# A change to a kernel

A Trainium2 kernel in raw Bass. Each change is traced through the code before it is run; then its result is given, and at the end why.

## The inputs

From the reference program:

~~~python
D_MODEL = 2048
BATCH = 1
SEQ = 128
DEPTH = 2
DEC_BATCH = 1
DEC_SEQ = 128
PAST_LEN = 128
GRID_W = 64
HEAD_DIM = 64
BLK = 128
A_HEADS = 8
A_KV_HEADS = 2
A_GROUP = A_HEADS // A_KV_HEADS
WIN = 128
DIFF_HEADS = 4
DIFF_V_DIM = 2 * HEAD_DIM
NA_HEADS = 8
NA_ROWS = 8
NA_COLS = 16
F_GROUPS = 4
F_GROUP_W = 128
N_BRANCH = 4
BR_W = A_HEADS * HEAD_DIM
IN_W = A_HEADS * HEAD_DIM + 2 * A_KV_HEADS * HEAD_DIM + 2 * DIFF_HEADS * 2 * HEAD_DIM + DIFF_HEADS * DIFF_V_DIM + 3 * NA_HEADS * HEAD_DIM + F_GROUPS * F_GROUP_W
N_GROUPS = 4
EXP_PER_GROUP = 4
N_EXPERTS = N_GROUPS * EXP_PER_GROUP
TOP_K = 2
D_EXPERT = 256
ROPE_BASE = 10000.0
EPS = 1e-6
NEG = -1e30
kernel_name = 'hybrid_diffusion_prefix_trunk_step'
F32 = jnp.float32
_drawn_inputs = setup_inputs
def setup_inputs(seed: int = 0) -> dict:
    key = jax.random.key(seed)
    ks = iter(jax.random.split(key, 40))
    def nrm(shape, scale=1.0):
        return jax.random.normal(next(ks), shape, F32) * scale
    D = D_MODEL
    return {
        'x_prompt': nrm((BATCH, SEQ, D)),
        'x_sample': nrm((DEC_BATCH, DEC_SEQ, D)),
        'cache_attn_k': nrm((DEC_BATCH, DEPTH, PAST_LEN, A_KV_HEADS, HEAD_DIM)),
        'cache_attn_v': nrm((DEC_BATCH, DEPTH, PAST_LEN, A_KV_HEADS, HEAD_DIM)),
        'cache_diff_k': nrm((DEC_BATCH, DEPTH, PAST_LEN, DIFF_HEADS, 2, HEAD_DIM)),
        'cache_diff_v': nrm((DEC_BATCH, DEPTH, PAST_LEN, DIFF_HEADS, DIFF_V_DIM)),
        'cache_na_k': nrm((DEC_BATCH, DEPTH, PAST_LEN, NA_HEADS, HEAD_DIM)),
        'cache_na_v': nrm((DEC_BATCH, DEPTH, PAST_LEN, NA_HEADS, HEAD_DIM)),
        'c': nrm((DEC_BATCH, D)),
        'c_ctx': nrm((D,)),
        'w_mod': nrm((DEPTH, D, 6 * D), D ** -0.5),
        'b_mod': nrm((DEPTH, 6 * D), 0.01),
        'norm1_g': 1.0 + nrm((DEPTH, D), 0.05),
        'w_in': nrm((DEPTH, D, IN_W), D ** -0.5),
        'attn_sink': nrm((DEPTH, A_HEADS)),
        'diff_lambda': nrm((DEPTH, 4, HEAD_DIM), 0.1),
        'diff_sub_g': 1.0 + nrm((DEPTH, DIFF_V_DIM), 0.05),
        'na_rpb': nrm((DEPTH, NA_HEADS, 2 * NA_ROWS - 1, 2 * NA_COLS - 1), 0.1),
        'w_branch': nrm((DEPTH, N_BRANCH, BR_W, D), BR_W ** -0.5),
        'w_gate': nrm((DEPTH, D, N_BRANCH * D), D ** -0.5),
        'b_gate': nrm((DEPTH, N_BRANCH * D), 0.01),
        'w_out': nrm((DEPTH, D, D), D ** -0.5),
        'norm2_g': 1.0 + nrm((DEPTH, D), 0.05),
        'w_router_group': nrm((DEPTH, D, N_GROUPS), D ** -0.5),
        'b_router_group': nrm((DEPTH, N_GROUPS), 0.01),
        'w_router_expert': nrm((DEPTH, D, N_EXPERTS), D ** -0.5),
        'b_router_expert': nrm((DEPTH, N_EXPERTS), 0.01),
        'w_exp_gate': nrm((DEPTH, N_EXPERTS, D, D_EXPERT), D ** -0.5),
        'w_exp_up': nrm((DEPTH, N_EXPERTS, D, D_EXPERT), D ** -0.5),
        'w_exp_down': nrm((DEPTH, N_EXPERTS, D_EXPERT, D), D_EXPERT ** -0.5),
        'final_g': 1.0 + nrm((D,), 0.05),
    }
def setup_inputs(seed=0):
    import zlib
    import numpy as np
    out = dict(_drawn_inputs(seed))
    spreads = {}
    factors = {'b_gate': 3.48,
     'b_router_group': 3.093,
     'attn_sink': 8.0,
     'na_rpb': 2.879,
     'b_router_expert': 3.01}
    for name, (base, spread) in spreads.items():
        noise = np.random.default_rng([zlib.crc32(name.encode()), seed]).standard_normal(out[name].shape)
        drawn = base * np.exp(spread * noise) if base else spread * noise
        out[name] = __import__('jax').numpy.asarray(drawn.astype(out[name].dtype))
    for name, factor in factors.items():
        out[name] = (out[name] * factor).astype(out[name].dtype)
    return out
~~~

## The kernel

This version passes the check below. Parts that the changes do not touch are left out, as marked.

~~~python
import math
from contextlib import ExitStack
import numpy as np
import concourse.bass as bass
from concourse import mybir
F32 = mybir.dt.float32
F32R = mybir.dt.float32r
U32 = mybir.dt.uint32
I32 = mybir.dt.int32
ALU = mybir.AluOpType
ACT = mybir.ActivationFunctionType
AX = mybir.AxisListType
P = 128
TILES = 2
PROMPT, SAMPLE = 0, 1
COLS = 512
KB = 4
# ... lines 18 to 20 left out
HALF = 2
HALVES = KB // HALF
HD = 64
EPS = 1e-6
GRID_W = 64
NA_ROWS, NA_COLS = 8, 16
PAD_W = 128
def need(engine, semaphore, count):
    if not (isinstance(count, int) and count <= 0):
        engine.wait_ge(semaphore, count)
class Cursor:
    def __init__(self):
        self.at = {}
        self.loop = None
        self.first = False
    def next(self, name):
        k = self.at.get(name, 0)
        self.at[name] = k + 1
        if self.loop is None:
            return k
        register, first, start, rates = self.loop
        return (register - first) * rates.get(name, 0) + k
    def done(self, name):
        k = self.next(name)
        self.at[name] -= 1
        return k
# ... lines 47 to 68 left out
def shape_constants():
# ... lines 70 to 77 left out
    ident = np.eye(P, dtype=np.float32)
    back = t // GRID_W * GRID_W + GRID_W - 1 - t % GRID_W
# ... lines 80 to 97 left out
    places, at = {}, 0
# ... lines 99 to 102 left out
def trunk(nc, io, places, sizes):
    D = io["x_prompt"].shape[2]
    DEPTH = io["attn_sink"].shape[0]
    NK = D // P
    NE, DE, IN_W = sizes
    NCH = D // COLS
    MODS = 6 * D // COLS
    UPC = NK // KB
    FIRST = 2 * D // COLS
    def mod_stage(l, stage):
        spans = {"fourier": [(l, MODS - 4, MODS - 3)], "attention": [(l, MODS - 3, MODS)]}
        if l + 1 < DEPTH:
            spans = {"fourier": [(l, MODS - 4, MODS - 2)], "attention": [(l, MODS - 2, MODS), (l + 1, 0, 4)],
                     "norm": [(l + 1, 4, FIRST)]}
        return [(m, c) for m, a, b in spans.get(stage, []) for c in range(a, b)]
# ... lines 118 to 120 left out
    STORES = 1 + 2 * NCH
    STAGES = ("fourier", "attention", "norm", "turn back")
    MOD_ORDER = [(0, c) for c in range(FIRST)] + [m for l in range(DEPTH) for s in STAGES for m in mod_stage(l, s)]
    A_H, B_H, C_H = 8, 4, 8
    AQ, AK, AV, BQ, BK, BV, CQ, CK, CV, FF = 0, 512, 640, 768, 1280, 1792, 2304, 2816, 3328, 3840
    IN_CHUNKS = IN_W // COLS
    IN_REST = IN_W - IN_CHUNKS * COLS
    GROUP_N = 4
# ... lines 129 to 134 stand in the diff
    with ExitStack() as ctx:
        spot = [(nc.sbuf_base + 31) // 32 * 32]
        def place(name, shape, dtype=F32, at=None):
            size = 4 * int(np.prod(shape[1:]))
            where = spot[0] if at is None else at
            t = nc.alloc_sbuf_tensor_at(name, shape, dtype, offset=where)
            if at is None:
                spot[0] += (size + 31) // 32 * 32
            return t
# ... lines 144 to 148 left out
        in_high = place("in_high", [P, NK, TILES, P], F32R)
        in_low = place("in_low", [P, NK, TILES, P], F32R)
        by_slot = place("by_slot", [P, NK, 2 * P], at=spot[0] - 32768)
        by_token_t = place("by_token_t", [P, NK, TILES, P], at=spot[0] - 16384)
        win_high = place("win_high", [P, NK, P], F32R, at=spot[0] - 16384)
        win_low = place("win_low", [P, NK, P], F32R, at=spot[0] - 8192)
        region = spot[0]
# ... lines 156 to 163 left out
        gate_mod_w = [place(f"gate_mod_w{i}", [P, KB, COLS], at=a) for i, a in enumerate((region + 32768, mix + 8192))]
        gate_mod_acc = place("gate_mod_acc", [P, 2, 2, COLS], at=mix)
        spot[0] += 4 * TILES * D
        hid_high = place("hid_high", [P, NE * 2, TILES, P], F32R, at=region)
        hid_low = place("hid_low", [P, NE * 2, TILES, P], F32R, at=region + 4 * NE * 2 * TILES * P)
        gate_row = place("gate_row", [P, TILES, D], at=mix)
        mixer_row = place("mixer_row", [P, TILES, D], at=region + 40960)
        merged_t_high = place("merged_t_high", [P, KB, TILES, P], F32R, at=region + 57344)
        merged_t_low = place("merged_t_low", [P, KB, TILES, P], F32R, at=region + 61440)
# ... lines 173 to 178 stand in the diff
        ones_at = spot[0] - 8192
        sig = place("sig", [P, TILES, COLS], at=spot[0] - 8192)
# ... lines 181 to 194 left out
        mod = place("mod", [P, 2, MODS * 4, 2])
        gains = place("gains", [P, 2 * DEPTH, NK])
        scale_t = place("scale_t", [P, NK, TILES])
# ... lines 198 to 219 left out
        sum_sq, rstd = small[:, 0:2], small[:, 2:4]
# ... lines 221 to 233 left out
        ident, mirror, mask = constant("ident"), constant("mirror"), constant("mask")
        fourier = constant("fourier")
        one = constant("which")[:, 1:2]
# ... lines 237 to 242 stand in the diff
        raw_in = [sem(f"raw_in{i}") for i in range(RAW_SLOTS)]
        high_ready, unit_used = sem("high_ready"), sem("unit_used")
        low_ready = [sem(f"low_ready{i}") for i in range(RAW_SLOTS)]
        chunk_read, gate_ready = sem("chunk_read"), sem("gate_ready")
        mod_in = [sem(f"mod_in{i}") for i in range(MOD_SLOTS)]
        dense_in = [sem(f"dense_in{i}") for i in range(2)]
        dense_used, dense_summed, dense_stored = sem("dense_used"), sem("dense_summed"), sem("dense_stored")
        mod_used, mod_copied, mod_turned, mod_stored = sem("mod_used"), sem("mod_copied"), sem("mod_turned"), sem("mod_stored")
        hid_turned, hid_high_ready, hid_stored = sem("hid_turned"), sem("hid_high_ready"), sem("hid_stored")
        start_in, start_turned, cond_sig, cond_ready = sem("start_in"), sem("start_turned"), sem("cond_sig"), sem("cond_ready")
# ... lines 253 to 258 stand in the diff
        cache_a_in, cache_bc_in, hankel_in, lam_in_s, router_in = sem("cache_a_in"), sem("cache_bc_in"), sem("hankel_in"), sem("lam_in_s"), sem("router_in")
        lam_sum_ready, lam_exp_ready = sem("lam_sum_ready"), sem("lam_exp_ready")
        hankel_ready = sem("hankel_ready")
        f_first, f_copied, f_second = sem("f_first"), sem("f_copied"), sem("f_second")
        qk_turned, qk_ready = sem("qk_turned"), sem("qk_ready")
        scored, top_ready, exp_ready, weights_ready = sem("scored"), sem("top_ready"), sem("exp_ready"), sem("weights_ready")
        p_turned, p_ready, pv_done, out_high, out_low = sem("p_turned"), sem("p_ready"), sem("pv_done"), sem("out_high"), sem("out_low")
        sub_squares, sub_mean, sub_root, sub_ready, sub_turned = sem("sub_squares"), sem("sub_mean"), sem("sub_root"), sem("sub_ready"), sem("sub_turned")
        row_cols_ready, rows_turned, rows_copied, rows_out, rows_in = sem("row_cols_ready"), sem("rows_turned"), sem("rows_copied"), sem("rows_out"), sem("rows_in")
        merged_turned, merged_high, merged_low = sem("merged_turned"), sem("merged_high"), sem("merged_low")
        routed, route_top, route_exp, comb_ready = sem("routed"), sem("route_top"), sem("route_exp"), sem("comb_ready")
        ones_ready = sem("ones_ready")
        final_in, gain_applied, prompt_scaled, sample_scaled = sem("final_in"), sem("gain_applied"), sem("prompt_scaled"), sem("sample_scaled")
        out_stored, cache_stored = sem("out_stored"), sem("cache_stored")
        x_ready = sem("x_ready")
        numbers_in, keys_ready, keys_spread, sort_ready = sem("numbers_in"), sem("keys_ready"), sem("keys_spread"), sem("sort_ready")
        unsort_turned, unsort_ready, comb_sorted = sem("unsort_turned"), sem("unsort_ready"), sem("comb_sorted")
        back_turned, back_copied = sem("back_turned"), sem("back_copied")
        sort_summed, slots_high, slots_low = sem("sort_summed"), sem("slots_high"), sem("slots_low")
        slots_kept = sem("slots_kept")
        windows_ready, window_high, window_low = sem("windows_ready"), sem("window_high"), sem("window_low")
        out_sorted_high, out_back, added = sem("out_sorted_high"), sem("out_back"), sem("added")
# ... lines 281 to 310 left out
        def _(sp):
# ... lines 312 to 459 left out
            for h in range(2):
                cols = slice(h * D // 2, (h + 1) * D // 2)
# ... lines 462 to 467 left out
        def _(act):
# ... lines 469 to 489 left out
            def split_early(half):
                if half == 0:
                    act.wait_ge(raw_in[at.parity("unit", RAW_SLOTS)], at.done(f"in{at.parity('unit', RAW_SLOTS)}") * 16 + 16)
                slot, part, u = at.parity("unit", RAW_SLOTS), at.parity("unit", SPLIT_SLOTS), at.done("unit")
                act.wait_ge(unit_used, (u - SPLIT_SLOTS) * HALVES + half + 1)
                ks = slice(half * HALF, (half + 1) * HALF)
                act.activation(high_w[:, part, ks, :], raw_w[:, slot, ks, :], ACT.Copy).then_inc(high_ready, 1)
                if half == HALVES - 1:
                    at.next("unit")
                    at.next(f"in{slot}")
            def mods_done():
                act.wait_ge(mod_used, mods_done.units)
            mods_done.units = UPC * FIRST
            def sum_squares(part):
                cols = slice((part + 1) * COLS if part else 0, (part + 2) * COLS)
                for t in range(TILES):
                    act.activation(square[:, t, cols], x[:, t, cols], ACT.Square, accum_out=parts_sq[:, t, part:part + 1]).then_inc(squares, 1)
            def modulate_quarter(l, g):
                act.wait_ge(scales_ready, KB * l + g + 1)
                for t in range(TILES):
# ... lines 510 to 512 left out
                    for k in range(KB):
                        kk = g * KB + k
                        done = act.activation(full[:, t, k * P:(k + 1) * P], turn_banks[t][:, k * P:(k + 1) * P], ACT.Identity,
                                              bias=mod[:, l, kk, t:t + 1], scale=scale_t[:, kk, t:t + 1])
# ... lines 517 to 525 left out
            for l in range(DEPTH):
# ... lines 527 to 588 left out
                def copy_qk(j):
# ... lines 590 to 592 left out
                    for i in range(TURNS[j]):
                        n = min(4, n_blocks(b, t) - 4 * i)
                        act.wait_ge(qk_turned, at.next("qk") + 1)
                        act.activation(qk_t[:, j % 2, 4 * i:4 * i + n, :],
                                       turn_banks[i % 2][:, 0:n * P].rearrange("p (k n) -> p k n", n=P), ACT.Copy,
                                       scale=HD ** -0.5 if i == 0 else 1.0).then_inc(qk_ready, 1)
                def exps(G):
# ... lines 600 to 606 left out
                    for r in range(4):
                        bank, c = score_row(G, r, t)
                        k = 4 * (G % 2) + r
                        done = act.activation(e_buf[:, G % 2, r * w:(r + 1) * w], bank[:, c:c + w], ACT.Exp,
                                              bias=neg_top[:, k:k + 1], accum_out=esum[:, k:k + 1])
# ... lines 612 to 667 left out
                def gates(n):
                    for b in range(4):
                        for j in range(UPC):
                            if b == 0 and j == 2:
# ... lines 672 to 674 left out
                                act.activation(bg_split[:, :], bg_raw[:, :], ACT.Copy).then_inc(bg_high, 1)
# ... lines 676 to 689 left out
                def merged_copies():
                    for t in range(TILES):
                        act.wait_ge(merged_turned, at.next("merged") + 1)
                        act.activation(merged_t_high[:, :, t, :], turn_banks[t][:, :].rearrange("p (k n) -> p k n", n=P), ACT.Copy).then_inc(merged_high, 1)
# ... lines 694 to 697 left out
                at.rounds(act, NCH, gates, W_OUT_SLOTS | {"chunk": NCH, "merged": TILES})
# ... lines 699 to 702 left out
                split_high()
                at.at["chunk"] += NCH
# ... lines 705 to 733 stand in the diff
                    for h in range(2):
                        act.activation(unsort[:, 2 * h:2 * h + 2, :, :].rearrange("p g t n -> p (g t n)"), turn_banks[h][:, :], ACT.Copy).then_inc(unsort_ready, 1)
                    act.activation(unsort_rest[:, :, :].rearrange("p t n -> p (t n)"), mod_bank[:, 0:TILES * P], ACT.Copy).then_inc(unsort_ready, 1)
                def gate_values(pair, after):
                    act.wait_ge(unit_used, (at.done("unit") - after) * HALVES)
                    need(act, chunk_read, at.done("chunk") - 1)
# ... lines 740 to 742 left out
                def hid_copy(e):
                    act.wait_ge(hid_turned, at.next("hid") + 1)
                    act.activation(hid_high[:, :, :, :].rearrange("p k t n -> p (k t n)")[:, bass.ds(e * 512, 512)],
                                   turn_banks[hid_copy.bank][:, :], ACT.Copy).then_inc(hid_high_ready, 1)
                def window_piece(j, first):
                    at.next("window")
                    if first is not None:
                        act.wait_ge(unit_used, (at.done("unit") - UPC + 1) * HALVES)
                        ks = slice(j * KB, (j + 1) * KB)
                        act.activation(win_high[:, ks, :], by_slot[:, ks, bass.ds(first, P)], ACT.Copy).then_inc(window_high, 1)
# ... lines 753 to 809 left out
            for h in range(2):
                cols = slice(h * D // 2, (h + 1) * D // 2)
                act.wait_ge(gain_applied, 1)
                act.activation(gained[:, SAMPLE, cols], gained[:, SAMPLE, cols], ACT.Copy,
                               scale=rstd[:, SAMPLE:SAMPLE + 1]).then_inc(sample_scaled, 1)
        @block.vector
        def _(dve):
# ... lines 817 to 850 left out
            def split_early(half):
                slot, part, u = at.parity("unit", RAW_SLOTS), at.parity("unit", SPLIT_SLOTS), at.done("unit")
                dve.wait_ge(high_ready, u * HALVES + half + 1)
                ks = slice(half * HALF, (half + 1) * HALF)
                dve.tensor_tensor(low_w[:, part, ks, :], raw_w[:, slot, ks, :], high_w[:, part, ks, :].bitcast(F32),
                                  ALU.subtract).then_inc(low_ready[slot], 1)
                if half == HALVES - 1:
                    at.next("unit")
# ... lines 859 to 863 left out
            def mod_store(layer, c):
# ... lines 865 to 867 left out
                dve.tensor_tensor(own, own, mod_bank[:, 0:8].rearrange("p (k w) -> p k w", w=2), ALU.add).then_inc(mod_stored, 1)
            def mod_step(units):
                for unit in range(max(units, 1)):
                    if at.done("mod_store") < at.done("mod_copy"):
                        mod_store(*MOD_ORDER[at.done("mod_store")])
                    if units:
                        at.at["mod_unit"] = at.done("mod_unit") + 1
                    if at.done("mod_unit") // UPC > at.done("mod_copy"):
                        mod_copy()
            def root_mean_square():
# ... lines 878 to 881 left out
                dve.tensor_scalar(sum_sq, sum_sq, 1.0 / D, EPS, ALU.mult, ALU.add).then_inc(mean_ready, 1)
                dve.wait_ge(root_ready, n + 1)
# ... lines 884 to 887 left out
            def scaled_quarters():
                for g in range(KB):
                    for t in range(TILES):
                        cols = slice(g * COLS, (g + 1) * COLS)
                        dve.tensor_scalar(normed[:, t, cols], x[:, t, cols], rstd[:, t:t + 1], None, ALU.mult).then_inc(quarter_scaled, 1)
            def low_quarter(l, g):
                for t in range(TILES):
                    dve.wait_ge(norm_high, 2 * KB * l + TILES * g + t + 1)
# ... lines 896 to 923 stand in the diff
            dve.tensor_copy(mod[:, :, :, :].rearrange("p l k w -> p (l k) w"),
                            mod_bank[:, 32:32 + DEPTH * MODS * 4].unsqueeze(2).broadcast_to([P, DEPTH * MODS * 4, 2]))
            dve.tensor_copy(gains[:, :, :].rearrange("p l k -> p (l k)"), mod_bank[:, 224:224 + 4 * NK])
            dve.tensor_tensor(cond[:, :, 0:2].rearrange("p k w -> p w k"),
                              mod_bank[:, 0:2 * NK].rearrange("p (w k) -> p w k", w=2),
                              sig[:, 0, 0:2 * NK].rearrange("p (w k) -> p w k", w=2), ALU.mult).then_inc(cond_ready, 1)
# ... lines 930 to 942 left out
            for l in range(DEPTH):
# ... lines 944 to 948 left out
                def w_in_pair(i):
                    unit_rows(i)
                    for d in range(DENSE):
                        slot = at.parity("dense", 2)
                        def products(k):
# ... lines 954 to 1017 left out
                def tops(G):
# ... lines 1019 to 1021 left out
                    for h in range(2):
                        bank, _ = score_row(G, h, t)
# ... lines 1024 to 1084 left out
                def merge(pair, b, n, after):
# ... lines 1086 to 1091 left out
                    cols = bass.ds(n * COLS, COLS)
# ... lines 1093 to 1102 left out
                def add_to_x(m, after):
# ... lines 1104 to 1107 left out
                    cols = slice(m * COLS, (m + 1) * COLS)
# ... lines 1109 to 1117 left out
                def unit_products(e, u):
                    c, j = e // UPC, e % UPC
                    slot = e % 2
                    def products(h):
# ... lines 1122 to 1175 left out
                gate_mod_store(1, NCH - 1)
# ... lines 1177 to 1179 left out
                add_to_x(1, 2)
                add_to_x(2, 1)
# ... lines 1182 to 1190 stand in the diff
                dve.drain()
                def best(cols):
                    for t in range(TILES):
                        dve.max(picked[:, t, :], route[:, t, cols])
                    dve.drain()
                    for t in range(TILES):
                        dve.max_index(picked_at[:, t, :], picked[:, t, :], route[:, t, cols])
# ... lines 1198 to 1200 left out
                dve.tensor_scalar(route[:, :, 41:42], picked[:, :, 0:1], -1.0, None, ALU.mult).then_inc(route_top, 1)
# ... lines 1202 to 1257 left out
                for t in range(TILES):
                    dve.tensor_scalar(comb[:, t, :], constant("which"), route[:, t, 44:45], route[:, t, 46:47], ALU.is_equal, ALU.mult)
                    dve.tensor_scalar(route[:, t, 48:64], constant("which"), route[:, t, 45:46], route[:, t, 47:48], ALU.is_equal, ALU.mult)
                dve.drain()
                dve.tensor_tensor(comb[:, :, :], comb[:, :, :], route[:, :, 48:64], ALU.add).then_inc(comb_ready, 1)
                for t in range(TILES):
# ... lines 1264 to 1277 stand in the diff
                    dve.tensor_copy(comb[:, :, :].rearrange("p t e -> p (t e)"), banks[4][:, 0:TILES * NE])
                    dve.drain()
                def hidden(pair, e):
                    n = at.next("hidden")
                    dve.wait_ge(gate_ready, n + 1)
                    need(dve, hid_turned, n)
# ... lines 1284 to 1287 left out
                def hid_rest(e, bank):
                    dve.wait_ge(hid_high_ready, at.next("hid") + 1)
                    cols = bass.ds(e * 512, 512)
# ... lines 1291 to 1341 left out
                def add_back(n, out):
                    dve.drain()
                    dve.wait_ge(out_back, at.next("add_back") * GROUP_N + GROUP_N)
                    cols = bass.ds(n * COLS, COLS)
# ... lines 1346 to 1376 left out
            for h in range(2):
                cols = slice(h * D // 2, (h + 1) * D // 2)
                dve.tensor_scalar(gained[:, PROMPT, cols], gained[:, PROMPT, cols], rstd[:, PROMPT:PROMPT + 1], None, ALU.mult).then_inc(prompt_scaled, 1)
        @block.tensor
        def _(pe):
            at = Cursor()
            def chunk(highs, lows, first_block, blocks, width=COLS, bias=None, before=None):
                pair = at.parity("chunk", 2)
                need(pe, chunk_read, at.next("chunk") - 1)
                for j in range(blocks // KB):
# ... lines 1387 to 1391 left out
                    for k in range(KB):
                        if k % HALF == 0:
                            pe.wait_ge(low_ready[slot], u * HALVES + k // HALF + 1)
                        kk = first_block + j * KB + k
# ... lines 1396 to 1406 left out
            def mod_units(units):
# ... lines 1408 to 1422 left out
            def mod_step(units):
                for unit in range(max(units, 1)):
                    if at.done("mod_unit") // UPC > at.done("mod_turn"):
                        mod_turn()
                    if units:
                        mod_units(1)
            def dense_sums(out, acc, chunks, count):
                need(pe, dense_stored, at.next("dense_sum") - 1)
# ... lines 1431 to 1434 left out
                            i = (d * 4 + k) * 2 + w
                            done = pe.matmul(out[:, i:i + 1], acc[:, d, w, k * P:(k + 1) * P], one, start=True, stop=True)
# ... lines 1437 to 1446 stand in the diff
                    i = 2 * KB * l + TILES * g + t
                    pe.wait_ge(quarter_scaled, i + 1)
                    need(pe, quarter_full, i - 1)
# ... lines 1450 to 1472 stand in the diff
                turn(mod_bank, 32 + l * MODS * 4, normed[0:MODS * 4, 0, (1 + l) * P:(2 + l) * P], MODS * 4)
            turn(mod_bank, 224, normed[0:4 * NK, 0, 3 * P:4 * P], 4 * NK).then_inc(start_turned, 1)
            pe.wait_ge(cond_ready, 1)
            turn_quarter(0, 0)
            for g in range(KB):
                mod_units(UPC)
# ... lines 1479 to 1481 left out
                mod_units(UPC)
                mod_turn()
# ... lines 1484 to 1489 stand in the diff
                        turn_quarter(l, j + 1)
                    pe.wait_ge(norm_low, 2 * KB * l + TILES * (j + 1))
                def w_in_pair(i):
                    for h in range(2):
                        chunk(in_high, in_low, 0, NK, before=before_unit if at.first and h == 0 else None)
                at.rounds(pe, IN_CHUNKS // 2, w_in_pair)
                chunk(in_high, in_low, 0, NK, IN_REST)
# ... lines 1497 to 1538 left out
                def scores(G):
# ... lines 1540 to 1543 left out
                    for r, (q, k, half, head) in enumerate(heads(b, g)):
                        rows = slice(half * HD, (half + 1) * HD)
                        bank, c = score_row(G, r, t)
# ... lines 1547 to 1592 left out
                def turn_normed():
                    pe.wait_ge(sub_ready, at.next("sub") + 1)
                    for h in range(B_H):
                        done = turn(banks[4], h * P, p_t[:, h, :])
                    done.then_inc(sub_turned, 1)
# ... lines 1598 to 1636 left out
                def gates(n):
                    for b in range(4):
                        chunk(in_high, in_low, 0, NK, bias=lambda pair: gate_bias(pair, b))
                        if b == 0 and not at.first:
                            pe.wait_ge(chunk_read, at.done("chunk") - 1)
# ... lines 1642 to 1647 left out
                        chunk(br_high, br_low, 4 * b, KB)
                        if b == 1 and not at.first:
                            w_out()
                        if b % 2:
                            for _ in range(UPC):
                                used = at.next("dense_done") + 1
# ... lines 1654 to 1666 stand in the diff
                    for k in range(KB):
                        done = turn(banks[i % 2], k * P, by_token_t[:, g * KB + k, t, :])
# ... lines 1669 to 1674 stand in the diff
                groups_of = ranks[:, 0:18].rearrange("p (t n) -> p t n", t=2)
                earlier = numbers[:, 2 * P:3 * P]
                pe.matmul(banks[4][:, 64:73], earlier, groups_of[:, 0, :], start=True, stop=True)
                pe.matmul(banks[4][:, 73:82], earlier, groups_of[:, 1, :], start=True, stop=False)
                pe.matmul(banks[4][:, 73:82], ones[:, :], groups_of[:, 0, :], start=False, stop=True)
# ... lines 1680 to 1692 stand in the diff
                    need(pe, slots_low, NK // 2 * l + q - 1)
                    for k in range(2):
                        for t in range(TILES):
                            kk = 2 * q + k
# ... lines 1697 to 1702 stand in the diff
                    pe.wait_ge(comb_ready, l + 1)
                    pe.wait_ge(windows_ready, l + 1)
# ... lines 1705 to 1725 left out
                def hid_turn(bank, half):
                    n = at.next("hid")
                    pe.wait_ge(chunk_read, at.done("chunk") - half)
# ... lines 1729 to 1733 left out
                def expert_chunk(turned_bank, piece, windows):
                    pair = at.parity("chunk", 2)
                    need(pe, chunk_read, at.next("chunk") - 1)
                    for j in range(UPC):
# ... lines 1738 to 1746 left out
                        for k in range(KB):
                            if k % HALF == 0:
                                pe.wait_ge(low_ready[slot], u * HALVES + k // HALF + 1)
                            kk = j * KB + k
# ... lines 1751 to 1778 left out
                def down_units(pair, g, windows):
                    for unit in (2 * g, 2 * g + 1):
# ... lines 1781 to 1783 left out
                        for k in range(KB):
                            if k % HALF == 0:
                                pe.wait_ge(low_ready[slot], u * HALVES + k // HALF + 1)
                            kk = unit * KB + k
# ... lines 1788 to 1804 left out
                def back(out, g, sorted_chunks):
# ... lines 1806 to 1809 left out
                def down_pair(i):
                    for h in range(2):
                        for g in range(GROUP_N):
                            pair = at.parity("chunk", 2)
                            need(pe, chunk_read, at.next("chunk") - 1)
                            of_windows(counts[g], lambda windows: down_units(pair, g, windows))
# ... lines 1816 to 1821 stand in the diff
            def norm_root(n):
                pool.wait_ge(mean_ready, n + 1)
                pool.tensor_tensor(rstd, sum_sq, minus_half[:, 0:TILES], ALU.pow).then_inc(root_ready, 1)
# ... lines 1825 to 1836 left out
def kernel(**inputs):
# ... lines 1838 to 1846 left out
    def units(name, w):
        k, n = w.shape[-2:]
        cols = min(COLS, n)
# ... lines 1850 to 1875 left out
~~~

## The check

Each version is built for the chip and then run in the instruction-level simulator with its race detector on. The run must end, and the outputs must be finite and agree with the reference within bounds. A version can fail by a data race, a semaphore race, a deadlock, NaN or inf, wrong values, a read of memory that it has not written, or a refusal by the build. The simulator fills memory that was never written with NaN and refuses most reads of bytes that still belong to an earlier tile.

## Change 1, to the kernel above

~~~diff
--- before.py
+++ after.py
@@ -129,6 +129,7 @@
     PER = NE // GROUP_N
     DOWN = GROUP_N * NCH
     LAYER_CHUNKS = IN_CHUNKS + 1 + (2 * 4 + NCH) * NCH + NE + DOWN
+    SORT_UNITS = (0, 0, 1, 1, 1, 1, 1, 3)
     EARLY = range(3, 3 + SPLIT_SLOTS * HALVES)
     W_OUT_SLOTS = {"unit": NCH} | {f"{n}{i}": NCH // RAW_SLOTS for n in ("in", "split") for i in range(RAW_SLOTS)}
     LAM = [0.8 - 0.6 * math.exp(-0.3 * l) for l in range(DEPTH)]
@@ -173,6 +174,9 @@
         normed = place("normed", [P, TILES, D], at=region + 4 * NE * 4 * TILES * P - 16384)
         square = place("square", [P, TILES, D], at=region + 16384)
         router_raw = place("router_raw", [P, NK, 20], at=region + 32768)
+        router_flat = place("router_flat", [P, 20 * NK + 12], at=region + 32768)
+        router_parts = place("router_parts", [P, TILES, P], at=region + 34304)
+        router_fold = place("router_fold", [P, 20], at=region + 35328)
         qk_t = place("qk_t", [P, 2, 12, P], at=mix)
         hankel = place("hankel", [P, C_H, P], at=mix + 8 * 12 * P)
         e_buf = place("e_buf", [P, 2, 1024])
@@ -237,6 +241,7 @@
         fold = const[:, places["fold"][0]:places["fold"][0] + 2]
         banks = [ctx.enter_context(nc.psum_tensor(f"bank{i}", [P, 512], F32)) for i in range(8)]
         turn_banks, mod_bank = banks[5:7], banks[7]
+        norm_banks = (banks[5], banks[6], banks[2], banks[3])
         back_banks = (turn_banks, (banks[4], mod_bank))
         def sem(name):
             return ctx.enter_context(nc.semaphore(name))
@@ -253,6 +258,7 @@
         pick_in, pick_ready, vectors_in = sem("pick_in"), sem("pick_ready"), sem("vectors_in")
         bg_in, bg_clear, bg_high, bg_ready = sem("bg_in"), sem("bg_clear"), sem("bg_high"), sem("bg_ready")
         squares, mean_ready, root_ready, normed_ready = sem("squares"), sem("mean_ready"), sem("root_ready"), sem("normed_ready")
+        act_normed, act_full, parts_summed, parts_ready = sem("act_normed"), sem("act_full"), sem("parts_summed"), sem("parts_ready")
         norm_turned, norm_full, norm_high, norm_low = sem("norm_turned"), sem("norm_full"), sem("norm_high"), sem("norm_low")
         quarter_scaled, quarter_turned, quarter_full, scales_ready = sem("quarter_scaled"), sem("quarter_turned"), sem("quarter_full"), sem("scales_ready")
         roped = sem("roped")
@@ -705,29 +711,46 @@
                 for part in range(3):
                     act.wait_ge(chunk_read, at.done("chunk") - 2 + part)
                     sum_squares(part)
+                act.wait_ge(root_ready, 2 * l + 2)
+                for g in (2, 3):
+                    cols = slice(g * COLS, (g + 1) * COLS)
+                    act.activation(normed[:, SAMPLE, cols], x[:, SAMPLE, cols], ACT.Copy, scale=rstd[:, SAMPLE:SAMPLE + 1]).then_inc(act_normed, 1)
+                for g in range(KB):
+                    act.wait_ge(norm_turned, 2 * KB * l + 2 * g + 2)
+                    for k in range(KB):
+                        kk = g * KB + k
+                        done = act.activation(by_token_t[:, kk, SAMPLE, :], norm_banks[(2 * g + 1) % 4][:, k * P:(k + 1) * P], ACT.Identity,
+                                              bias=mod[:, l, 48 + kk, SAMPLE:SAMPLE + 1], scale=scale_t[:, kk, SAMPLE:SAMPLE + 1])
+                    done.then_inc(act_full, 1)
                 def copy_back(i):
                     act.wait_ge(back_turned, at.next("back_turned") + 1)
                     act.activation(by_token[:, i % 2, i // 2 * COLS:(i // 2 + 1) * COLS], banks[i % 2][:, :], ACT.Copy).then_inc(back_copied, 1)
-                for i in range(2):
+                for i in range(KB):
                     copy_back(i)
                 act.wait_ge(route_top, 2 * l + 1)
                 for t in range(TILES):
                     done = act.activation(route[:, t, 64:68], route[:, t, 0:4], ACT.Exp, bias=route[:, t, 41:42],
                                           accum_out=route[:, t, 42:43])
                 done.then_inc(route_exp, 1)
+                for i in range(KB, 2 * KB):
+                    copy_back(i)
                 act.wait_ge(route_top, 2 * l + 2)
                 act.activation(route[:, :, 43:44], route[:, :, 43:44], ACT.Exp).then_inc(route_exp, 1)
-                for i in range(2, 2 * KB):
-                    copy_back(i)
                 mods_done.units += UPC * len(mod_stage(l, "norm") + mod_stage(l, "turn back"))
                 for q in range(NK // 2):
                     act.wait_ge(sort_summed, NK // 2 * l + q + 1)
                     src = banks[2 + q % 2][:, :].rearrange("p (k n) -> p k n", k=2)
                     act.activation(win_high[:, 2 * q:2 * q + 2, :], src[:, :, 0:P], ACT.Copy).then_inc(slots_high, 1)
                     act.activation(by_slot[:, 2 * q:2 * q + 2, :], src, ACT.Copy).then_inc(slots_kept, 1)
+                    if mod_stage(l, "norm"):
+                        continue
                     if q == EARLY[0]:
                         mods_done()
                     if q in EARLY:
+                        split_early((q - EARLY[0]) % HALVES)
+                if mod_stage(l, "norm"):
+                    mods_done()
+                    for q in EARLY:
                         split_early((q - EARLY[0]) % HALVES)
                 def unsort_copies():
                     act.wait_ge(unsort_turned, l + 1)
@@ -896,28 +919,28 @@
                     dst = slice(g * KB, (g + 1) * KB)
                     dve.tensor_tensor(in_low[:, dst, t, :], full[:, t, :].rearrange("p (k n) -> p k n", n=P),
                                       in_high[:, dst, t, :].bitcast(F32), ALU.subtract).then_inc(norm_low, 1)
-            def norm2(l, mod_units=0):
-                shift, scale, gain = 48, 64, 2 * l + 1
+            def norm2(l):
+                dve.tensor_tensor(router_fold[:, :], ident[:, 0:20], ident[:, 32:52], ALU.add)
+                dve.memset(router_flat[:, 20 * NK:20 * NK + 12], 0.0)
+                dve.scalar_tensor_tensor(scale_t[:, :, :], mod[:, l, 64:64 + NK, :], 1.0,
+                                         gains[:, 2 * l + 1, :].unsqueeze(2).broadcast_to([P, NK, 2]), ALU.add, ALU.mult)
+                for c in (64, 96):
+                    dve.drain()
+                    dve.tensor_tensor(router_fold[:, :], router_fold[:, :], ident[:, c:c + 20], ALU.add)
                 root_mean_square()
-                dve.drain()
-                dve.scalar_tensor_tensor(scale_t[:, :, :], mod[:, l, scale:scale + NK, :], 1.0,
-                                         gains[:, gain, :].unsqueeze(2).broadcast_to([P, NK, 2]), ALU.add, ALU.mult)
-                def scaled(t):
-                    dve.tensor_scalar(normed[:, t, :], x[:, t, :], rstd[:, t:t + 1], None, ALU.mult).then_inc(normed_ready, 1)
-                scaled(0)
-                for i in range(2 * KB):
-                    t, g = i // KB, i % KB
-                    n = at.next("norm_group")
-                    dve.wait_ge(norm_turned, n + 1)
-                    dve.drain()
+                for g, t in ((0, 0), (0, 1), (1, 0), (1, 1), (2, 0), (3, 0)):
+                    cols = slice(g * COLS, (g + 1) * COLS)
+                    dve.tensor_scalar(normed[:, t, cols], x[:, t, cols], rstd[:, t:t + 1], None, ALU.mult).then_inc(normed_ready, 1)
+                for g in range(KB):
+                    dve.wait_ge(norm_turned, 2 * KB * l + 2 * g + 1)
                     for k in range(KB):
                         kk = g * KB + k
-                        done = dve.tensor_scalar(by_token_t[:, kk, t, :], turn_banks[i % 2][:, k * P:(k + 1) * P],
-                                                 scale_t[:, kk, t:t + 1], mod[:, l, shift + kk, t:t + 1], ALU.mult, ALU.add)
+                        done = dve.tensor_scalar(by_token_t[:, kk, PROMPT, :], norm_banks[2 * g % 4][:, k * P:(k + 1) * P],
+                                                 scale_t[:, kk, 0:1], mod[:, l, 48 + kk, 0:1], ALU.mult, ALU.add)
                     done.then_inc(norm_full, 1)
-                    if i == 0:
-                        scaled(1)
-                    mod_step(mod_units)
+                dve.wait_ge(parts_summed, l + 1)
+                dve.tensor_copy(router_parts[:, :, :].rearrange("p t n -> p (t n)"), banks[4][:, 0:TILES * P]).then_inc(parts_ready, 1)
+                mod_step(len(mod_stage(l, "norm")) * UPC // 4)
             dve.wait_ge(cond_sig, 1)
             dve.memset(cond[:, :, :], 0.0)
             dve.drain()
@@ -1182,9 +1205,9 @@
                 add_to_x(3, 0)
                 dve.wait_ge(router_in, 32 * (l + 1))
                 dve.memset(route[:, :, 0:8], -3e38)
-                norm2(l, len(mod_stage(l, "norm")) * UPC // (2 * KB))
+                norm2(l)
                 dve.wait_ge(routed, l + 1)
-                logits = banks[4][:, 0:64].rearrange("p (t n) -> p t n", t=2)
+                logits = banks[4][:, 2 * P:2 * P + 64].rearrange("p (t n) -> p t n", t=2)
                 for a, n, c in ((0, 4, 0), (8, 16, 4)):
                     dve.tensor_tensor(route[:, :, a:a + n], logits[:, :, c:c + n],
                                       router_b[:, l, c:c + n].unsqueeze(1).broadcast_to([P, 2, n]), ALU.add)
@@ -1264,14 +1287,19 @@
                     for g in range(GROUP_N):
                         done = dve.tensor_scalar(sort_windows[:, t, g, :], numbers[:, 0:P], in_window[:, t, g:g + 1], None, ALU.is_equal)
                 done.then_inc(windows_ready, 1)
-                for _ in range(2 * KB):
-                    mod_step(len(mod_stage(l, "turn back")) * UPC // (2 * KB))
-                mod_step(0)
+                mod_step(len(mod_stage(l, "norm")) * UPC // 4)
                 for q in range(NK // 2):
                     dve.wait_ge(slots_kept, NK // 2 * l + q + 1)
                     src = banks[2 + q % 2][:, :].rearrange("p (k n) -> p k n", k=2)[:, :, 0:P]
                     dve.tensor_tensor(win_low[:, 2 * q:2 * q + 2, :], src, win_high[:, 2 * q:2 * q + 2, :].bitcast(F32), ALU.subtract).then_inc(slots_low, 1)
-                    if q in EARLY:
+                    if not mod_stage(l, "norm"):
+                        if q in EARLY:
+                            split_early((q - EARLY[0]) % HALVES)
+                    elif q:
+                        mod_step(SORT_UNITS[q])
+                if mod_stage(l, "norm"):
+                    mod_step(0)
+                    for q in EARLY:
                         split_early((q - EARLY[0]) % HALVES)
                 def comb_copy():
                     dve.wait_ge(comb_sorted, l + 1)
@@ -1437,10 +1465,15 @@
                 done.then_inc(dense_summed, 1)
             def turn(bank, col, src, width=P):
                 return pe.transpose(bank[:, col:col + width], src, ident[0:src.shape[0], 0:src.shape[0]])
-            def route_logits(i):
-                t, g = i // KB, i % KB
-                for k in range(g * KB, (g + 1) * KB):
-                    done = pe.matmul(banks[4][:, t * 32:t * 32 + 20], by_token_t[:, k, t, :], router_raw[:, k, :], start=k == 0, stop=k == NK - 1)
+            def keep_clock(bank, operand, products):
+                for _ in range(products):
+                    pe.matmul(bank[:, :], operand[:, 0:P], operand, start=True, stop=True)
+            def route_parts(i):
+                t, g = i % 2, i // 2
+                for k in range(KB):
+                    kk = g * KB + k
+                    done = pe.matmul(banks[4][32 * k:32 * k + 32, t * P:(t + 1) * P], router_flat[:, 20 * kk:20 * kk + 32],
+                                     by_token_t[:, kk, t, :], start=g == 0, stop=g == KB - 1)
                 return done
             def turn_quarter(l, g):
                 for t in range(TILES):
@@ -1450,23 +1483,31 @@
                     for k in range(KB):
                         done = turn(turn_banks[t], k * P, normed[:, t, (g * KB + k) * P:(g * KB + k + 1) * P])
                     done.then_inc(quarter_turned, 1)
-            def norm2(mods=0):
+            def norm2(l, mods):
+                def turn_normed(i):
+                    t, g = i % 2, i // 2
+                    if t and g >= 2:
+                        pe.wait_ge(act_normed, 2 * l + g - 1)
+                    else:
+                        pe.wait_ge(normed_ready, 6 * l + min(i + 1, 4) + (g - 1 if g >= 2 else 0))
+                    for k in range(KB):
+                        done = turn(norm_banks[i % 4], k * P, normed[:, t, (g * KB + k) * P:(g * KB + k + 1) * P])
+                    done.then_inc(norm_turned, 1)
+                for i in range(4):
+                    turn_normed(i)
                 for i in range(2 * KB):
-                    t, g = i // KB, i % KB
-                    n = at.next("norm_group")
-                    if g == 0:
-                        pe.wait_ge(normed_ready, at.next("norm") + 1)
-                    need(pe, norm_full, n - 1)
-                    for k in range(KB):
-                        done = turn(turn_banks[i % 2], k * P, normed[:, t, (g * KB + k) * P:(g * KB + k + 1) * P])
-                    done.then_inc(norm_turned, 1)
-                    mod_step(mods)
-                    if i >= 2:
-                        route_logits(i - 2)
-                pe.wait_ge(norm_full, at.done("norm_group") - 1)
-                route_logits(2 * KB - 2)
-                pe.wait_ge(norm_full, at.done("norm_group"))
-                route_logits(2 * KB - 1).then_inc(routed, 1)
+                    pe.wait_ge(act_full if i % 2 else norm_full, KB * l + i // 2 + 1)
+                    done = route_parts(i)
+                    if i + 4 < 2 * KB:
+                        turn_normed(i + 4)
+                    elif i == 2 * KB - 1:
+                        done.then_inc(parts_summed, 1)
+                    if i % 2:
+                        mod_step(mods)
+                pe.wait_ge(parts_ready, l + 1)
+                for t in range(TILES):
+                    done = pe.matmul(banks[4][:, 2 * P + t * 32:2 * P + t * 32 + 20], router_parts[:, t, :], router_fold[:, :], start=True, stop=True)
+                done.then_inc(routed, 1)
             pe.wait_ge(start_in, 16 * (3 + DEPTH + 2 * DEPTH))
             turn(mod_bank, 0, normed[0:2 * NK, 0, 0:P], 2 * NK)
             for l in range(DEPTH):
@@ -1484,6 +1525,8 @@
             pe.wait_ge(pick_ready, 1)
             for l in range(DEPTH):
                 if l:
+                    pe.wait_ge(added, NCH * l - 1)
+                    keep_clock(turn_banks[0], hid_low[:, 0:2, :, :].rearrange("p k t n -> p (k t n)"), 20)
                     turn_quarter(l, 0)
                 def before_unit(j):
                     if l and j + 1 < KB:
@@ -1654,13 +1697,15 @@
                         if b == 3:
                             dense_sums(mod_bank, gate_mod_acc, (1,), used)
                 at.rounds(pe, NCH, gates, {n: k for n, k in W_OUT_SLOTS.items() if n[:2] != "in"} | {"chunk": NCH, "merged": TILES})
+                keep_clock(turn_banks[0], in_high[:, 0:2, :, :].rearrange("p k t n -> p (k t n)"), 12)
                 pe.wait_ge(chunk_read, at.done("chunk"))
                 turn_merged()
                 w_out()
                 pe.wait_ge(dense_stored, STORES * (l + 1))
                 pe.wait_ge(router_in, 32 * (l + 1))
-                norm2(len(mod_stage(l, "norm")) * UPC // (2 * KB))
-                mod_step(0)
+                keep_clock(turn_banks[0], in_high[:, 0:2, :, :].rearrange("p k t n -> p (k t n)"), 24)
+                mods = len(mod_stage(l, "norm")) * UPC // 16
+                norm2(l, mods)
                 def turn_back(i):
                     t, g = i % 2, i // 2
                     need(pe, back_copied, 2 * KB * l + i - 1)
@@ -1669,6 +1714,7 @@
                     done.then_inc(back_turned, 1)
                 for i in range(2):
                     turn_back(i)
+                mod_step(0)
                 pe.wait_ge(keys_ready, l + 1)
                 pe.wait_ge(numbers_in, 16 * (l + 1))
                 pe.wait_ge(ones_ready, l + 1)
@@ -1680,13 +1726,10 @@
                 for t in range(TILES):
                     done = pe.matmul(banks[4][:, 82:91], ones[:, :], groups_of[:, t, :], start=t == 0, stop=t == 1)
                 done.then_inc(keys_spread, 1)
-                mods = len(mod_stage(l, "turn back")) * UPC // (2 * KB)
-                mod_step(mods)
-                mod_step(mods)
                 for i in range(2, 2 * KB):
                     turn_back(i)
-                    mod_step(mods)
-                mod_step(0)
+                    if i in (2, 3, 5, 7):
+                        mod_step(mods)
                 pe.wait_ge(sort_ready, l + 1)
                 pe.wait_ge(back_copied, 2 * KB * (l + 1))
                 for q in range(NK // 2):
@@ -1697,6 +1740,9 @@
                             done = pe.matmul(banks[2 + q % 2][:, k * 2 * P:(k + 1) * 2 * P], by_token[:, t, kk * P:(kk + 1) * P], sort[:, t, :],
                                              start=t == 0, stop=t == 1)
                     done.then_inc(sort_summed, 1)
+                    if q:
+                        mod_step(mods * SORT_UNITS[q])
+                mod_step(0)
                 counts = [pe.value_load(spans[0:1, 1, g * PER:g * PER + 1], min_val=0, max_val=2 * P) for g in range(GROUP_N)]
                 pe.wait_ge(slots_low, NK // 2 * (l + 1))
                 def sort_outputs():
@@ -1816,6 +1862,7 @@
                             if g or h or not at.first:
                                 back(back_banks[h if g else (h + 1) % 2], (g - 1) % GROUP_N, at.done("chunk") - 1)
                 at.rounds(pe, NCH // 2, down_pair)
+                keep_clock(banks[2 * (at.done("chunk") % 2)], hid_high[:, 0:2, :, :].rearrange("p k t n -> p (k t n)"), 9)
                 back(back_banks[1], GROUP_N - 1, at.done("chunk"))
         @block.gpsimd
         def _(pool):
~~~

### Trace

1. Hunks in order.
- `SORT_UNITS`, eight entries, sum 8.
- New SBUF views `router_flat` (region+32768), `router_parts` (+34304), `router_fold` (+35328).
- `norm_banks` = banks 5, 6, 2, 3.
- Semaphores `act_normed`, `act_full`, `parts_summed`, `parts_ready`.
- ACT: scales SAMPLE quarters 2, 3; evacuates SAMPLE groups; `copy_back` split 4+4; `split_early` moved when the "norm" stage is non-empty.
- DVE `norm2`: builds `router_fold`, pads `router_flat`, six scaled quarters, PROMPT evacuation, `router_parts` copy.
- DVE logits read moves to column 256; mod steps redistributed.
- PE: `keep_clock`, `route_parts`, new `norm2`, four `keep_clock` calls, mod steps moved.

2. Layout. NK=16, KB=4, UPC=4, FIRST=8, MODS=24. `router_flat` is 332×4 = 1328 bytes, ending at 34096. `router_parts` is 1024 bytes, 34304 to 35328; `router_fold` ends at 35408. `square` ends at 16384+16384 = 32768 and `mixer_row` starts at 40960. `normed` starts at 4·16·4·2·128−16384 = 49152. All three views lie inside `gate_mod_w[0]` (32768 to 40960), and DVE writes them after `gate_mod_store(1, NCH - 1)`. No live overlap appears in the printed lines.

3. Who writes `router_flat`? Columns 0:320 are the bytes of `router_raw`, loaded by a DMA whose lines are left out; the diff has no SP hunk. `alloc_sbuf_tensor_at` aliases the same address, so the bytes are router weights. Does reading them under the second name count as another tile's data? The passing kernel already aliases heavily, but that settles nothing here; the treatment of this alias rests on unseen behaviour and stays open as a risk. Columns 320:332 come from the memset, which precedes the `normed_ready` increments on DVE that PE waits for. Trip kk=15 reads 300:332, inside the tensor.

4. Neighbours on DVE at the head of `norm2`. `dve.memset(route[:, :, 0:8])` is unrelated. `router_fold` is written, then read after `dve.drain()` in each of the two trips. The inputs `ident[:, 0:20]` and `ident[:, 32:52]` both start at partition 0. The `dve.drain()` after `root_mean_square()` is removed, so `rstd` is read right after `wait_ge(root_ready, n + 1)`; `rstd` is written by Pool, and that semaphore orders it. Line 884 onward is left out. `scale_t` is written before two drains, which covers the DVE reads. ACT reads it after `norm_turned`, which follows `normed_ready` from later DVE instructions.

5. Counts at l=0. DVE's `normed_ready` order: (0,0)=1, (0,1)=2, (1,0)=3, (1,1)=4, (2,0)=5, (3,0)=6. PE waits 1, 2, 3, 4 for i=0..3; i=4 gives 4+1 = 5; i=6 gives 4+2 = 6; i=5 waits `act_normed` 1 and i=7 waits 2. At l=1 the offsets are 6 and 2, matching the per-layer totals. `root_ready`: two norms a layer, so norm2 of layer l is 2l+2. `norm_turned` rises 8 a layer: DVE waits 2g+1 on bank `2g % 4`, ACT waits 2g+2 on bank `(2g+1) % 4`, as PE writes `norm_banks[i % 4]`. `norm_full` and `act_full` rise 4 a layer, and PE waits `KB*l + i//2 + 1` before `turn_normed(i + 4)` reuses bank i%4. The counts agree.

6. Accumulation in `route_parts`. Output is `banks[4][32k:32k+32, t*128:(t+1)*128]`, with `start=g == 0`.
- i=0 (t=0, g=0): start on each quadrant k, columns 0:128 written, bits set.
- i=1 (t=1, g=0): start again in the same bank and the same four quadrants.
The Trainium skill, "PSUM — Partial Sum Buffer", states that a `first_mm` matmul clears the written-bits over the whole 2 KiB bank on the quadrants it writes, and that a second open group in one bank × quadrant that also begins with `first_mm` makes the first group's next matmul overwrite its partial sum, without error. So i=1 clears the bits of columns 0:128.
- i=2 (t=0, g=1, no start): bits clear, so the g=0 partial is overwritten.
- i=3 (t=1, g=1): bits set, adds correctly.
- i=4, 6 add onto PROMPT; i=5, 7 add onto SAMPLE.
The PROMPT logits lose blocks kk=0..3, a quarter of the contraction. The removed `route_logits` used `t, g = i // KB, i % KB`, which finished tile 0 before tile 1 started. The values stay finite, as every column is written. Group and expert choice and the combine weights for prompt tokens change for many of the 128 tokens. This fault is certain on every schedule.

7. The fold. `router_fold[p, j]` is 1 for p = j, 32+j, 64+j, 96+j, so rows 20..31 of each quadrant get weight zero, and their contents are finite products. The two fold matmuls each use start and stop on columns 256:276 and 288:308, single matmuls that overwrite. DVE's view from column 256 with n=32 reads 0:20 of each, which matches. They follow `parts_ready`, so the DVE copy of bank 4 is finished.

8. Mod units at l=0. The "norm" stage holds 4 chunks, 16 units, `mods` = 1. PE: 4 in `norm2`, 4 at i in (2, 3, 5, 7), and SORT_UNITS[1:] = 8, total 16. DVE: 4 + 4 + 8 = 16. Chunk one completes on PE inside `norm2` before `parts_ready` is awaited; DVE's `mod_step(4)` comes after the `parts_ready` increment, and PE's turn comes at `mod_step(0)` after `routed`. Chunk two completes at i=7; DVE copies it after `windows_ready`; PE turns it at q=1. Chunk three completes at q=5 on both engines and chunk four at q=7. No cycle is visible; the bodies of `mod_copy` and `mod_turn` are left out.

9. `copy_back` reorder. ACT does copies 0..3 before the first `route_exp`. PE's turns 2 and 3 come after `keys_ready`. Is `keys_ready` dependent on the first `route_exp`? If DVE waits for `route_exp` before it increments `keys_ready`, ACT, DVE and PE would wait in a cycle. Lines 1202 to 1257 are left out. The old code ran both exps before copy 2, which allows either order; group keys need only the argmax. The printed lines do not decide this.

10. `keep_clock`. Operands are [128, 512] float32r, output one bank. The call after `added >= NCH*l - 1` writes bank 5 = `back_banks[0][0]`; the last `add_back` uses `back_banks[1]`, so three completed additions free bank 5. The 12-product call after the gates rounds writes bank 5 before `turn_merged`; the last ACT read of it is ordered through waits in `w_out`, left out. The 24-product call follows the last `w_out`, which consumes the merged copies. The final call writes `banks[2 * (chunk % 2)]`, the pair of the next chunk, without a printed `chunk_read` wait; its previous reader is the chunk two back, and the wait inside `back` (lines 1806 to 1809, called with `done("chunk") - 1`) is left out. A race here is possible but not shown.

11. Weighing. Steps 3, 9 and 10 leave open a refused read, a deadlock and a race, each resting on lines left out. Step 6 rests on printed lines and the skill page, and on a chip it holds on every schedule: the second `start` at i=1 discards the first quarter of the PROMPT router sums. The run is forecast to end with finite but wrong prompt outputs.

Verdict before the run: it gives wrong values (chance of passing: 7 in 100).

### Result

The version read memory that it had not written, or went out of bounds.

~~~text
RuntimeError: Attempt to read data for sbuf tensor router_flat_79 (id: 36) accessed memory that's potentially conflicting with
  - router_raw_78 (line 141, 
~~~

## Trying a fix

Step 3 left this alias open: `router_flat_79` (id 36) is read over bytes the unseen load likely wrote as `router_raw_78`, whose allocation is line 141 in the cut message. One tensor must own them, viewed as `router_raw`. Step 6's lost PROMPT partial is mended too: only product zero may start.

~~~diff
--- before.py
+++ after.py
@@ -174,6 +174,6 @@
         normed = place("normed", [P, TILES, D], at=region + 4 * NE * 4 * TILES * P - 16384)
         square = place("square", [P, TILES, D], at=region + 16384)
-        router_raw = place("router_raw", [P, NK, 20], at=region + 32768)
         router_flat = place("router_flat", [P, 20 * NK + 12], at=region + 32768)
+        router_raw = router_flat[:, 0:20 * NK].rearrange("p (k n) -> p k n", n=20)
         router_parts = place("router_parts", [P, TILES, P], at=region + 34304)
         router_fold = place("router_fold", [P, 20], at=region + 35328)
@@ -1474,5 +1474,5 @@
                     kk = g * KB + k
                     done = pe.matmul(banks[4][32 * k:32 * k + 32, t * P:(t + 1) * P], router_flat[:, 20 * kk:20 * kk + 32],
-                                     by_token_t[:, kk, t, :], start=g == 0, stop=g == KB - 1)
+                                     by_token_t[:, kk, t, :], start=i == 0, stop=g == KB - 1)
                 return done
             def turn_quarter(l, g):
~~~

The load and the products now name one tensor of 332 columns at the same offset, so ownership agrees. At i=0 each quadrant is started once; i=1 finds clear bits and overwrites, and later groups add. The left-out load must accept a view, which is likely. The unseen `keys_ready` order and the banks and operands of `keep_clock` could still hide a deadlock, a race or another refused read, so the chance stays moderate. Chance of passing: 64 in 100.

The patched version stopped with an error in the simulator.

~~~text
RuntimeError: I-13042: start=False matmul into bank4 outside an open accumulation group in that PSUM bank (none started, already stopped, or the data belongs to another group): missing start=True?
~~~

### A second try, on top of the first

The alias refusal no longer shows; the message now rejects a `start=False` product, so the PSUM half of the first patch fell short. Product i=0 starts columns 0:128 of `bank4`, but i=1 writes 128:256 with no start, and i=6 stops before i=7 adds without one. The cut-down text does not name which product was refused. Restoring `start=g == 0` would restore step 6's overlap. One unbroken group for each sum avoids both. The fold adds all four quadrants, so quadrant g can hold the four blocks that `route_parts(i)` already has: k=0 starts, k=3 stops, and no other write to `bank4` comes between. A later start in that quadrant clears written-bits, not the finished data. This keeps the banks, the waits and the copy unchanged.

~~~diff
--- before.py
+++ after.py
@@ -1473,6 +1473,6 @@
                 for k in range(KB):
                     kk = g * KB + k
-                    done = pe.matmul(banks[4][32 * k:32 * k + 32, t * P:(t + 1) * P], router_flat[:, 20 * kk:20 * kk + 32],
-                                     by_token_t[:, kk, t, :], start=i == 0, stop=g == KB - 1)
+                    done = pe.matmul(banks[4][32 * g:32 * g + 32, t * P:(t + 1) * P], router_flat[:, 20 * kk:20 * kk + 32],
+                                     by_token_t[:, kk, t, :], start=k == 0, stop=k == KB - 1)
                 return done
             def turn_quarter(l, g):
~~~

Eight groups of four products fill the four quadrants for both tiles, each started and stopped before the next, so no partial sum depends on bits that another start clears. `router_fold` still sums rows j, 32+j, 64+j and 96+j into all 16 blocks. No semaphore count changes. The summation order differs only by rounding. What remains is the unseen order around `keys_ready` and the `keep_clock` banks, which this run may be the first to reach. Chance of passing: 74 in 100.

The patched version passed the check.

The run confirms the two patches together, not on a chip; the view was never tested alone. The view gives the same bytes one name, so that half only quiets the check. The patches also remove the overlap of step 6, whose wrong sums no run showed. The first try's "only product zero may start" fits the written-bits of a chip in the layout it kept, though the simulator refused the patch that used it; in the passing patch all eight calls of `route_parts` start a group at k=0. Given up is the spread of a call's four products over four column tiles.

## Why change 1 failed

The rule that decides the case is the simulator's, as the check states it: it refuses most reads of bytes that still belong to an earlier tile. Before the change, `route_logits` read the weights as `router_raw`. `gate_mod_w[0]` and `hid_low` already began at `region + 32768`, but the weights were not read through either. Only the checker objects to the new read: the bytes are the router weights, whose load is left out but unchanged by the diff, and `pe.wait_ge(router_in, 32 * (l + 1))` orders them.

The second rule concerns PSUM: in this kernel the simulator wants a product with `start=False` to fall in a PSUM bank where an accumulation group is open, started and not already stopped. By the Trainium skill, "PSUM — Partial Sum Buffer", the original `start=g == 0` would give wrong sums on a chip (not run). The old loop finished one tile's sum before it started the other's.

The trace in hindsight. Step 3 reached the place and left it open: "the treatment of this alias rests on unseen behaviour and stays open as a risk". The behaviour was not unseen: the check states that most reads of bytes still belonging to an earlier tile are refused. The printed code had the rest: the separate `place` calls of `router_raw` and `router_flat` at `region + 32768`, no SP hunk, and only `dve.memset(router_flat[:, 20 * NK:20 * NK + 12], 0.0)` writing under the new name. Step 11 then filed it among risks "resting on lines left out" and ranked step 6 first.

The order was also wrong: the read of `router_flat[:, 0:32]` comes at i=0, the second `start` of step 6 at i=1. Step 6 agrees with the skill page, but no run reached its wrong sums: the patched version sums each group without a break. The counts in steps 5 and 8 recount correctly. Step 2's closing claim, "No live overlap appears in the printed lines", is false: it left out `router_raw`, whose 1280 bytes from `region + 32768` lie under `router_flat` and hold the weights that `route_parts` reads.

To carry over. When a change adds a second SBUF tensor at the address of an existing one to read it in another shape, check that every byte read is written under the new name first, or make the new shape a view of the tensor that owns the bytes. A read that the simulator refuses stops the run, so it ranks ahead of a wrong-value fault that shows only in the outputs.
